# A change to a kernel

A Trainium2 kernel in Tile for eight cores. Each change is traced through the code before it is run; then its result is given, and at the end why.

## The inputs

From the reference program:

~~~python
D_MODEL = 2048
BATCH = 1
SEQ = 256
DEPTH = 1
GRID_W = 64
NA_HEADS = 16
NA_HEAD_DIM = 64
NA_WIDTH = NA_HEADS * NA_HEAD_DIM
WIN_ROWS = 8
WIN_COLS = 16
F_GROUPS = 4
F_GROUP_DIM = 256
F_WIDTH = F_GROUPS * F_GROUP_DIM
MIX_IN_WIDTH = 3 * NA_WIDTH + F_WIDTH
N_BRANCHES = 2
N_GROUPS = 4
EXPERTS_PER_GROUP = 8
N_EXPERTS = N_GROUPS * EXPERTS_PER_GROUP
TOP_K = 2
D_EXPERT = 512
EXPERT_BLOCK = 128
N_MOD = 6
EPS = 1e-6
NEG_INF = -1e30
kernel_name = 'hybrid_na_fnet_hmoe_encoder'
_drawn_inputs = setup_float32
def setup_float32(seed: int = 0) -> dict:
    key = jax.random.key(0)
    ks = jax.random.split(key, 24)
    L, D = DEPTH, D_MODEL
    return {
        'x': _normal(ks[0], (BATCH, SEQ, D), 1.0),
        'c': _normal(ks[1], (BATCH, D), 1.0),
        'norm1_g': 1.0 + _normal(ks[2], (L, D), 0.02),
        'norm2_g': 1.0 + _normal(ks[3], (L, D), 0.02),
        'ada_w': _normal(ks[4], (L, D, N_MOD * D), 0.5 * D ** -0.5),
        'ada_b': _normal(ks[5], (L, N_MOD * D), 0.02),
        'mix_in_w': _normal(ks[6], (L, D, MIX_IN_WIDTH), D ** -0.5),
        'na_rpb': _normal(ks[7], (L, NA_HEADS, 2 * WIN_ROWS - 1, 2 * WIN_COLS - 1), 0.1),
        'na_out_w': _normal(ks[8], (L, NA_WIDTH, D), NA_WIDTH ** -0.5),
        'fourier_out_w': _normal(ks[9], (L, F_WIDTH, D), F_WIDTH ** -0.5),
        'branch_gate_w': _normal(ks[10], (L, D, N_BRANCHES * D), D ** -0.5),
        'branch_gate_b': _normal(ks[11], (L, N_BRANCHES * D), 0.02),
        'mix_out_w': _normal(ks[12], (L, D, D), D ** -0.5),
        'router_group_w': _normal(ks[13], (L, D, N_GROUPS), D ** -0.5),
        'router_group_b': _normal(ks[14], (L, N_GROUPS), 0.01),
        'router_expert_w': _normal(ks[15], (L, D, N_EXPERTS), D ** -0.5),
        'router_expert_b': _normal(ks[16], (L, N_EXPERTS), 0.01),
        'expert_w_gate': _normal(ks[17], (L, N_EXPERTS, D, D_EXPERT), D ** -0.5),
        'expert_w_up': _normal(ks[18], (L, N_EXPERTS, D, D_EXPERT), D ** -0.5),
        'expert_w_down': _normal(ks[19], (L, N_EXPERTS, D_EXPERT, D), D_EXPERT ** -0.5),
        'final_g': 1.0 + _normal(ks[20], (D,), 0.02),
    }
def setup_float32(seed=0):
    import zlib
    import numpy as np
    out = dict(_drawn_inputs(seed))
    spreads = {}
    factors = {'norm1_g': 8.0,
     'norm2_g': 6.378,
     'ada_b': 3.294,
     'na_rpb': 8.0,
     'branch_gate_b': 8.0,
     'router_group_b': 8.0,
     'router_expert_b': 8.0,
     'final_g': 2.879}
    for name, (base, spread) in spreads.items():
        noise = np.random.default_rng([zlib.crc32(name.encode()), seed]).standard_normal(out[name].shape)
        drawn = base * np.exp(spread * noise) if base else spread * noise
        out[name] = jnp.asarray(drawn.astype(out[name].dtype))
    for name, factor in factors.items():
        out[name] = (out[name] * factor).astype(out[name].dtype)
    return out
def setup_inputs():
    return {k: jnp.asarray(v).astype(jnp.bfloat16) for k, v in setup_float32(0).items()}
~~~

## The kernel

This version passes the check below. Parts that the changes do not touch are left out, as marked.

~~~python
import ml_dtypes
import numpy as np
import concourse.bass as bass
from concourse.libnrt import PhysicalAddress
from concourse.replica_groups import get_dma_mask_from_physical, logical_to_physical_core_id
from concourse import mybir
C = ("core_a", "core_b", "hbm")
GROUPS = [list(range(8))]
BF, F16, F32 = mybir.dt.bfloat16, mybir.dt.float16, mybir.dt.float32
ACT = mybir.ActivationFunctionType
ALU = mybir.AluOpType
AX = mybir.AxisListType
ET = mybir.EngineType
EPS = 1e-6
D = 2048
CAP = 64
KB = 1024
def input_shard_spec():
    return {
        "na_rpb": (None, C, None, None),
        "na_out_w": (None, None, C),
        "fourier_out_w": (None, None, C),
        "mix_out_w": (None, None, C),
        "router_group_w": (None, C, None),
        "router_expert_w": (None, C, None),
        "expert_w_gate": (None, C, None, None),
        "expert_w_up": (None, C, None, None),
        "expert_w_down": (None, C, None, None),
    }
def _tables():
    col = np.arange(128) % 64
    cs = np.clip(col - 8, 0, 48)
    ok = (col[None, :64] >= cs[:, None]) & (col[None, :64] < cs[:, None] + 16)
    mask = np.where(ok, 0.0, -1e30).astype(np.float32)
    return mask[::-1].astype(ml_dtypes.bfloat16)
def kernel(tc, ins, outs):
# ... lines 37 to 40 left out
    SYNC = mybir.DependencyInfo(mybir.DependencyClass.Sync, mybir.DependencyReason.DATA)
    with (
        tc.sbuf_pool(name="big", bufs=1) as big,
        tc.sbuf_pool(name="ms", bufs=1) as ms,
        tc.tile_pool(name="dr", bufs=1, space=bass.MemoryType.DRAM) as drp,
        tc.psum_pool(name="pp", bufs=6) as pp,
        tc.psum_pool(name="pq", bufs=1) as pqp,
        tc.manual_schedule(),
    ):
        def bt(name, shape, dt, off):
            return big.tile(shape, dt, name=name, offset=off * KB)
        def mt(name, shape, dt):
            return ms.tile(shape, dt, name=name)
        npb = [0]
        def ps(shape, dt=F32):
            npb[0] += 1
            return pp.tile(shape, dt, name=f"ps{npb[0]}", tag="b")
# ... lines 58 to 76 left out
        def rsqrt_act(ss, n):
            nr[0] += 1
            y = mt(f"ry{nr[0]}", [128, n], F32)
            nc.scalar.activation(y[:], ss, ACT.Sqrt, scale=1.0 / D, bias=epc[:])
            nc.vector.reciprocal(y[:], y[:])
            return y
# ... lines 83 to 85 left out
        def wdma(o, i, depth=4, swap=False):
            n = o.shape[1] // 2
            for j, sl in enumerate((slice(0, n), slice(n, 2 * n))):
                src = i[:, bass.ds((other if j else side) * n, n)] if swap else i[:, sl]
                ins_ = nc.sync.dma_start(out=o[:, sl], in_=src)
                if len(hist) >= depth:
                    tc.add_manual_dep(ins_.ins, hist[-depth].ins.name, SYNC, reason="pace")
                hist.append(ins_)
        def kp(ap):
            return ap.rearrange("(k p) f -> p k f", p=128)
        def allgather(dst, src, pat):
            with tc.collective(replica_groups=GROUPS, shared_outs=[dst], sems=1) as cc:
                inc = cc.remote_dma_broadcast_einops(dst, src, remote_sem=cc.sems[0], repeat=pat)
                cc.wait_inc(cc.sems[0], inc, acquire=[dst])
# ... lines 100 to 117 left out
        pd = drp.tile([2, 1024], BF, name="pd")
# ... lines 119 to 127 left out
        ada = ins["ada_w"][0]
        def load256(name, src, off, swap=False):
            w = bt(name, [128, 16, 256], BF, off)
            src = kp(src)
            for hf in range(2):
                wdma(w[:, hf * 8:hf * 8 + 8, :], src[:, bass.ds((other if hf else side) * 8, 8) if swap else slice(hf * 8, hf * 8 + 8), :])
            return w
        def load_ada(name, piece, off):
            return load256(name, ada[:, bass.ds(pid * 256 + piece * D, 256)], off)
# ... lines 137 to 172 left out
        idf = mt("idf", [128, 128], F32)
        idb = mt("idb", [128, 128], BF)
        tab = mt("tab", [128, 512], F16)
        id16, rev16, tri16, one16 = (tab[:, 128 * i:128 * i + 128] for i in range(4))
        nc.vector.tensor_scalar(idb[:], t16[:, 0:128], t16[:, 128:129], None, ALU.is_equal)
        nc.vector.tensor_scalar(idf[:], t16[:, 0:128], t16[:, 128:129], None, ALU.is_equal)
        nc.vector.tensor_scalar(id16, t16[:, 0:128], t16[:, 128:129], None, ALU.is_equal)
# ... lines 180 to 194 left out
        pvb = ps([128, 48], BF)
        nc.tensor.transpose(pvb[:], vb[:], idb[0:48, 0:48])
        pva = ps([128, 128], BF)
        nc.tensor.transpose(pva[:], va[:], idb[:])
        vbt = mt("vbt", [128, 3, 16], F32)
        nc.vector.tensor_copy(vbt[:].rearrange("p a b -> p (a b)"), pvb[:])
# ... lines 201 to 207 left out
        for g in range(4):
            pt = ps([128, 4, 256], BF)
            for t in range(2):
                for a in range(4):
                    k = 4 * g + a
                    nc.tensor.transpose(pt[:, a, t * 128:t * 128 + 128], x[:, t, k * 128:k * 128 + 128], idb[:])
            xT.append(pt)
        rs = rsqrt_act(ss[:], 2)
# ... lines 216 to 239 left out
        def gemv_cols(wa, wb):
            p = ps([128, 4, 2])
            first = True
            for i, w in enumerate((wa, wb)):
                for k in range(16):
                    for j in range(2):
                        nc.tensor.matmul(p[:, i * 2 + j, :], w[:, k, j * 128:j * 128 + 128], chl[:, k, :],
                                         start=first, stop=(i == 1 and k == 15 and j == 1), skip_group_check=True)
                        first = False
            return p
        def mod_pair(p, dst, piece_sc, piece_sh, gain):
            m4 = mt(f"m4_{piece_sc}", [128, 2, 2], F32)
            nc.vector.tensor_reduce(m4[:].rearrange("p a b -> p (a b)"), p[:], AX.X, ALU.add)
            t2 = mt(f"m2_{piece_sc}", [128, 2], F32)
            nc.vector.tensor_tensor(t2[:], m4[:, 0, :], own[:, piece_sc, :], ALU.add)
            nc.vector.scalar_tensor_tensor(dst[:, 0:2], t2[:], 1.0, gain, ALU.add, ALU.mult)
            nc.vector.tensor_tensor(dst[:, 2:4], m4[:, 1, :], own[:, piece_sh, :], ALU.add)
        pg = gemv_cols(w_sc1, w_sh1)
        def scale_x(g):
            nc.vector.tensor_tensor(xr[:, bass.ds((other if g // 2 else side) * 8 + (g % 2) * 4, 4), :], xT[g][:], rsb[:].broadcast_to([128, 4, 256]), ALU.mult)
# ... lines 260 to 264 left out
        def warm(n, after=None):
            p = ps([128, 512])
            if after is not None:
                nc.tensor.matmul(p[:, 0:2], idf[:], after, start=True, stop=True)
            for i in range(n):
                nc.tensor.matmul(p[:], id16, tab[:], start=True, stop=True)
# ... lines 271 to 274 left out
        def make_h(hf):
            nc.vector.tensor_copy(modl[:, 4 * hf:4 * hf + 4, :], modall[:, bass.ds((other if hf else side) * 4, 4), :])
            for g in range(4 * hf, 4 * hf + 4):
                sl = slice(2 * g, 2 * g + 2)
                for a in range(2):
                    k = 2 * g + a
                    nc.vector.tensor_scalar(xr[:, k, :], xr[:, k, :], modl[:, g, a:a + 1], modl[:, g, 2 + a:3 + a], ALU.mult, ALU.add)
                nc.scalar.copy(hhi[:, sl, :], xr[:, sl, :])
        make_h(0)
        for g in range(4):
            sl = slice(2 * g, 2 * g + 2)
            eng = nc.vector if g >= 2 else nc.gpsimd
            eng.tensor_tensor(hlo[:, sl, :], xr[:, sl, :], hhi[:, sl, :], ALU.subtract)
        half = bass.ds((pid % 2) * 128, 128)
        for i in range(2):
# ... lines 290 to 296 left out
        block = tc.collective(replica_groups=GROUPS, shared_outs=[rqk[:], rvu[:], ag1_f], sems=3)
# ... lines 298 to 300 left out
        def proj(p, w, h, first, last):
            for k in range(8):
                for j in range(2):
                    nc.tensor.matmul(p[:, j, :], w[:, k, j * 128:j * 128 + 128], h[:, k, :], start=(first and k == 0 and j == 0),
                                     stop=(last and k == 7 and j == 1), skip_group_check=True)
        for k in range(8):
            for p, w in ((pq, wq), (pk, wk)):
                for j in range(2):
                    nc.tensor.matmul(p[:, j, :], w[:, k, j * 128:j * 128 + 128], hhi[:, k, :], start=(k == 0 and j == 0), stop=False, skip_group_check=True)
        proj(pq, wq, hlo, False, True)
        proj(pk, wk, hlo, False, True)
        sc = [ps([128, 2, 256]) for _ in range(2)]
        for h in range(2):
            for t in range(2):
                nc.tensor.matmul(sc[h][:, t, :], rev16, bm[:, h, 128 - 128 * t:384 - 128 * t], start=(t == 0), stop=False, skip_group_check=True)
        proj(pu, wu, hhi, True, True)
        for k in range(8):
            for t in range(2):
                nc.tensor.matmul(pv[:, t, :], hhi[:, k, t * 128:t * 128 + 128], wv[:, k, :], start=(k == 0 and t == 0), stop=(k == 7 and t == 1), skip_group_check=True)
        sqk = bt("sqk", [128, 2, 256], F32, 170)
        svu = bt("svu", [128, 768], F16, 174)
# ... lines 322 to 343 left out
        for t in range(2):
            for h in range(2):
                hs = slice(64 * h, 64 * h + 64)
                nc.tensor.matmul(sc[h][:, t, :], qk[hs, 0, t * 128:t * 128 + 128], qk[hs, 1, :], start=False, stop=True, skip_group_check=True)
        make_h(1)
        for h in range(2):
# ... lines 350 to 368 left out
        def gate(b, j):
            p = ps([128, 256])
            for k in range(16):
                nc.tensor.matmul(p[:], bg[b][:, k, j * 128:j * 128 + 128], hhi[:, k, :], start=(k == 0), stop=(k == 15))
            nc.scalar.activation(gt[:, b, j, :], p[:], ACT.Tanh, scale=0.5, bias=hb[:, b * 2 + j:b * 2 + j + 1])
        gate(0, 0)
        po = ps([128, 256])
        s1 = ms.tile([128, 2, 256], F16, name="s1", tag="s", bufs=2)
# ... lines 377 to 386 left out
        py = ps([128, 256])
# ... lines 388 to 394 left out
        for b, j in ((1, 0), (0, 1), (1, 1)):
            gate(b, j)
        gbc = mt("gbc", [128, 2, 256], F32)
        gbc = mt("gbc", [128, 2, 256], F32)
        grow = [None, None]
        def gemv_rows(w, i):
            p = ps([2, 256])
            for k in range(16):
                nc.tensor.matmul(p[:], chl[:, k, :], w[:, k, :], start=(k == 0), stop=(k == 15))
            grow[i] = bt(f"grow{i}", [2, 256], F32, 42 if i == 0 else 47)
            nc.vector.tensor_copy(grow[i][:], p[:])
        def gate_bcast(i, f):
            p = ps([128, 256])
            nc.tensor.matmul(p[:], onf[0:2, :], grow[i][:], start=True, stop=False)
            nc.tensor.matmul(p[:], one16[0:1, :], gb[:, i, :], start=False, stop=True)
            nc.scalar.mul(gbc[:, i, :], p[:], f)
        s2 = ms.tile([128, 2, 256], F16, name="s2", tag="s", bufs=2)
        ab = bt("ab", [128, 2, 256], F32, 40)
        for j in range(2):
            p = ps([128, 2, 256])
            for b in range(2):
                for r in range(8):
                    nc.tensor.matmul(p[:, b, :], wno[b][:, r, j * 128:j * 128 + 128], ag1[:, r, b, :], start=(r == 0), stop=(r == 7))
            nc.vector.scalar_tensor_tensor(ab[:], gt[:, :, j, :], 1.0, p[:], ALU.add, ALU.mult)
            nc.vector.tensor_tensor(s2[:, j, :], ab[:, 0, :], ab[:, 1, :], ALU.add)
        ag2 = bt("ag2", [128, 8, 2, 256], F16, 148)
        allgather(ag2[:].rearrange("p r a b -> p r (a b)"), s2[:].rearrange("p a b -> p (a b)"), "R p f -> S p R f")
        gemv_rows(w_g1, 0)
        gate_bcast(0, 0.5)
        pfr = ps([128, 292])
        nc.tensor.matmul(pfr[:], one16[0:1, :], frow[:], start=True, stop=True)
        nc.scalar.copy(frb[:], pfr[:])
        rp = mt("rp", [128, 79], F32)
        nc.vector.memset(rp[:, 78:79], 0.0)
        mod_pair(gemv_cols(w_sc2, w_sh2), rp[:, 74:78], 4, 3, own2[:, 1, :])
        x1 = mt("x1", [128, 2, 256], F32)
        px = ps([128, 2, 256])
        for t in range(2):
            for k in range(16):
                r, j = divmod(k, 2)
                nc.tensor.matmul(px[:, t, :], ag2[:, r, j, t * 128:t * 128 + 128], wout[:, k, :], start=(k == 0), stop=(k == 15))
        wrf = mt("wrf", [128, 2, 36], F32)
        nc.vector.tensor_copy(wrf[:], wr[:])
        pc0 = ps([36, 1])
        for j in range(2):
            nc.tensor.matmul(pc0[:], wrf[:, j, :], rp[:, 76 + j:77 + j], start=(j == 0), stop=(j == 1))
        nc.vector.tensor_copy(rp[0:36, 78:79], pc0[:])
        nc.vector.tensor_tensor(x1[:], px[:], gbc[:, 0:1, :].broadcast_to([128, 2, 256]), ALU.mult)
        nc.vector.tensor_tensor(x1[:], x1[:], xs[:], ALU.add)
        s3 = ms.tile([128, 512], F16, name="s3", tag="s", bufs=2)
        nc.vector.tensor_copy(s3[:], x1[:].rearrange("p t f -> p (t f)"))
        junk = bt("junk", [128, 256], F32, 47)
        for t in range(2):
            nc.scalar.activation(junk[:], x1[:, t, :], ACT.Square, accum_out=rp[:, 72 + t:73 + t])
        xaT = bt("xaT", [128, 2, 256], F32, 44)
        pt = ps([128, 2, 256])
        for j in range(2):
            for t in range(2):
                nc.tensor.transpose(pt[:, j, t * 128:t * 128 + 128], x1[:, t, j * 128:j * 128 + 128], idf[:])
            nc.vector.tensor_scalar(xaT[:, j, :], pt[:, j, :], rp[:, 74 + j:75 + j], None, ALU.mult)
        pl = ps([128, 2, 36])
        for t in range(2):
            for j in range(2):
                nc.tensor.matmul(pl[:, t, :], xaT[:, j, t * 128:t * 128 + 128], wrf[:, j, :], start=(j == 0), stop=(j == 1))
        nc.vector.tensor_copy(rp[:, 0:72], pl[:].rearrange("p t f -> p (t f)"))
        agx = bt("agx", [128, 8, 2, 256], F16, 156)
        agr = bt("agr", [128, 8, 79], F32, 164)
        agx_f = agx[:].rearrange("p r a b -> p r (a b)")
        with tc.collective(replica_groups=GROUPS, shared_outs=[agx_f, agr[:]], sems=2) as cc:
            i1 = cc.remote_dma_broadcast_einops(agx_f, s3[:], remote_sem=cc.sems[0], repeat="R p f -> S p R f")
            i2 = cc.remote_dma_broadcast_einops(agr[:], rp[:], remote_sem=cc.sems[1], repeat="R p f -> S p R f")
            cc.wait_inc(cc.sems[1], i2, acquire=[agr[:]])
            cc.wait_inc(cc.sems[0], i1, acquire=[agx_f])
        once = [168, 172, 176, 180]
        ring = list(range(0, 140, 4))
        ring = ring[:10] + ring[12:]
        nch = [0]
        def chunk(shape, src):
            i = nch[0]
            nch[0] += 1
            w = bt(f"ch{i}", shape, BF, once[i] if i < 4 else ring[(i - 4) % len(ring)])
            wdma(w[:], src)
            return w
        chunks = []
        for e in range(4):
            wg, wu_ = kp(ins["expert_w_gate"][0, e]), kp(ins["expert_w_up"][0, e])
            wd = ins["expert_w_down"][0, e].rearrange("(k p) f -> p k f", p=128)
            gu = []
            for kc in range(4):
                sl = slice(kc * 4, kc * 4 + 4)
                gu.append((chunk([128, 4, 512], wg[:, sl, :]), chunk([128, 4, 512], wu_[:, sl, :])))
            chunks.append((gu, [chunk([128, D], wd[:, f, :]) for f in range(4)]))
        S = mt("S", [128, 75], F32)
        nc.vector.tensor_reduce(S[:, 72:74], agr[:, :, 72:74].rearrange("p r f -> p f r"), AX.X, ALU.add)
        nc.vector.tensor_reduce(S[:, 74:75], agr[:, :, 78:79].rearrange("p r f -> p f r"), AX.X, ALU.add)
        scol = mt("scol", [36, 128], F32)
        nc.scalar.copy(scol[:], S[0:36, 74:75].broadcast_to([36, 128]))
        pcst = ps([128, 36])
        nc.tensor.matmul(pcst[:], scol[:], idf[0:36, 0:36], start=True, stop=True)
        nc.vector.tensor_reduce(S[:, 0:72], agr[:, :, 0:72].rearrange("p r f -> p f r"), AX.X, ALU.add)
        r2 = rsqrt(S[:, 72:74], 2)
        cst = mt("cst", [128, 36], F32)
        nc.vector.tensor_tensor(cst[:], pcst[:], rb, ALU.add)
        lg = mt("lg", [128, 2, 36], F32)
        for t in range(2):
            nc.vector.scalar_tensor_tensor(lg[:, t, :], S[:, t * 36:t * 36 + 36], r2[:, t:t + 1], cst[:], ALU.mult, ALU.add)
        gm = mt("gm", [128, 2], F32)
        nc.vector.tensor_reduce(gm[:], lg[:, :, 0:4], AX.X, ALU.max)
        def bc(ap, n):
            return ap.unsqueeze(2).broadcast_to([128, 2, n])
        oh = mt("oh", [128, 2, 4], F32)
        nc.vector.tensor_tensor(oh[:], lg[:, :, 0:4], bc(gm[:], 4), ALU.is_equal)
        ge = mt("ge", [128, 2, 4], F32)
        nc.vector.tensor_tensor(ge[:], lg[:, :, 0:4], bc(gm[:], 4), ALU.subtract)
        nc.scalar.activation(ge[:], ge[:], ACT.Exp)
        gz = mt("gz", [128, 2], F32)
        nc.vector.tensor_reduce(gz[:], ge[:], AX.X, ALU.add)
        nc.vector.tensor_scalar(oh[:], oh[:], -1.0, 1e30, ALU.add, ALU.mult)
        sel = mt("sel", [128, 2, 32], F32)
        for t in range(2):
            nc.vector.tensor_tensor(sel[:, t, :].rearrange("p (g e) -> p g e", g=4), lg[:, t, 4:36].rearrange("p (g e) -> p g e", g=4),
                                    oh[:, t, :].unsqueeze(2).broadcast_to([128, 4, 8]), ALU.add)
        m1 = mt("m1", [128, 2], F32)
        m2 = mt("m2", [128, 2], F32)
        o1 = mt("o1", [128, 2, 32], F32)
        o2 = mt("o2", [128, 2, 32], F32)
        nc.vector.tensor_reduce(m1[:], sel[:], AX.X, ALU.max)
        nc.vector.tensor_tensor(o1[:], sel[:], bc(m1[:], 32), ALU.is_equal)
        nc.vector.scalar_tensor_tensor(sel[:], o1[:], -1e30, sel[:], ALU.mult, ALU.add)
        nc.vector.tensor_reduce(m2[:], sel[:], AX.X, ALU.max)
        nc.vector.tensor_tensor(o2[:], sel[:], bc(m2[:], 32), ALU.is_equal)
        w2 = mt("w2", [128, 2], F32)
        w1 = mt("w1", [128, 2], F32)
        nc.vector.tensor_tensor(w2[:], m2[:], m1[:], ALU.subtract)
        nc.scalar.activation(w2[:], w2[:], ACT.Exp)
        nc.vector.scalar_tensor_tensor(w1[:], w2[:], 1.0, gz[:], ALU.add, ALU.mult)
        nc.vector.reciprocal(w1[:], w1[:])
        nc.vector.tensor_tensor(w2[:], w2[:], w1[:], ALU.mult)
        warm(10, gm[:])
        a2s = mt("a2s", [128, 8, 4], F32)
        nc.gpsimd.tensor_copy(a2s[:], agr[:, :, 74:78])
        mine = bass.ds(pid * 4, 4)
        s32 = mt("s32", [128, 2, 32], F32)
        nc.vector.tensor_tensor(s32[:], o1[:], o2[:], ALU.add)
        s32h = mt("s32h", [128, 2, 32], F16)
        nc.vector.tensor_copy(s32h[:], s32[:])
        pos = ps([128, 2, 32])
        nc.tensor.matmul(pos[:, 0, :], tri16, s32h[:, 0, :], start=True, stop=True)
        nc.tensor.matmul(pos[:, 1, :], one16, s32h[:, 0, :], start=True, stop=False)
        nc.tensor.matmul(pos[:, 1, :], tri16, s32h[:, 1, :], start=False, stop=True)
        pcnt = ps([1, 32])
        for t in range(2):
            nc.tensor.matmul(pcnt[:], one16[:, 0:1], s32h[:, t, :], start=(t == 0), stop=(t == 1))
        poss = mt("poss", [128, 2, 4], F32)
        nc.vector.tensor_copy(poss[:], pos[:, :, mine])
        sr = mt("sr", [128, 2, 4], F32)
        nc.vector.tensor_tensor(sr[:], s32[:, :, mine], bc(r2[:], 4), ALU.mult)
        G = bt("G", [128, 2, 4, CAP], F16, 148)
        for t in range(2):
            for e in range(4):
                nc.vector.tensor_scalar(G[:, t, e, :], iota, poss[:, t, e:e + 1], sr[:, t, e:e + 1], ALU.is_equal, ALU.mult)
        pc = mt("pc", [128, 2, 2, 32], F16)
        nc.vector.tensor_copy(pc[:, 0], pos[:])
        c2 = mt("c2", [128, 2, 32], F32)
        nc.gpsimd.tensor_tensor(c2[:], o1[:], bc(w1[:], 32), ALU.mult)
        c3 = mt("c3", [128, 2, 32], F32)
        nc.gpsimd.tensor_tensor(c3[:], o2[:], bc(w2[:], 32), ALU.mult)
        nc.gpsimd.tensor_tensor(pc[:, 1], c2[:], c3[:], ALU.add)
        xg = bt("xg", [128, 16, 4 * CAP], BF, 140)
        for g in range(8):
            p = ps([128, 2, 4 * CAP])
            for a in range(2):
                for t in range(2):
                    nc.tensor.matmul(p[:, a, :], agx[:, g, t, a * 128:a * 128 + 128], G[:, t].rearrange("p e s -> p (e s)"), start=(t == 0), stop=(t == 1))
            for a in range(2):
                if a:
                    nc.scalar.activation(xg[:, 2 * g + a, :], p[:, a, :], ACT.Identity, scale=agr[:, g, 74 + a:75 + a], bias=agr[:, g, 76 + a:77 + a])
                else:
                    nc.vector.tensor_scalar(xg[:, 2 * g + a, :], p[:, a, :], agr[:, g, 74 + a:75 + a], agr[:, g, 76 + a:77 + a], ALU.mult, ALU.add)
        most = mt("most", [1, 1], mybir.dt.int32)
        nc.vector.tensor_reduce(most[:], pcnt[:], AX.X, ALU.max)
        pcT = bt("pcT", [128, 2, 256], F16, 164)
        nc.vector.memset(pcT[:], 0.0)
        pt = ps([32, 2, 256], F16)
        for i in range(2):
            for t in range(2):
                nc.tensor.transpose(pt[:, i, t * 128:t * 128 + 128], pc[:, i, t, :], id16)
        nc.vector.tensor_copy(pcT[0:32], pt[:])
        E = bt("E", [128, 32, 64], F16, 152)
        nc.gpsimd.tensor_copy(E[:], id16[:, 0:32].unsqueeze(2).broadcast_to([128, 32, 64]))
        CmT = bt("CmT", [128, 16, 256], F16, 176)
        def build_combine(pr):
            for r in range(8):
                e0 = 4 * r + 2 * pr
                p = ps([128, 2, 256])
                nc.tensor.matmul(p[:].rearrange("p a b -> p (a b)"), E[:, e0:e0 + 2, :].rearrange("p a b -> p (a b)"),
                                 pcT[:].rearrange("p a b -> p (a b)"), start=True, stop=True)
                pw = bt(f"pw{e0}", [128, 256], F32, 165 + r % 2)
                nc.scalar.copy(pw[:], p[:, 1, :])
                nc.vector.scalar_tensor_tensor(CmT[:, 2 * r + pr, :], p[:, 0, :], ioc, pw[:], ALU.is_equal, ALU.mult)
        recv = [bt(f"recv{i}", [128, 8, 256], BF, 168 + 4 * i) for i in range(2)]
        moe = pqp.tile([128, 2, 512], F32, name="moe")
        zer = mt("zer", [128, 256], BF)
        nc.gpsimd.memset(zer[:], 0.0)
        for h in range(2):
            nc.tensor.matmul(moe[:, h, 0:256], idb[:], zer[:], start=True, stop=True)
        def exchange(lo, hi, pr):
            dst = recv[pr][lo:hi]
            with tc.collective(replica_groups=GROUPS, shared_outs=[dst], sems=1) as cc:
                inc = cc.remote_dma_broadcast_einops(dst, Y[pr][lo:hi, :].rearrange("p (s f) -> p s f", s=8), remote_sem=cc.sems[0], rearrange="R p S f -> S p R f")
                cc.wait_inc(cc.sems[0], inc, acquire=[dst])
        Y = []
        def beyond_capacity():
            cwm = mt("cwm", [128, 2, 4], F32)
            banks = [ps([128, 2, 256]) for _ in range(4)]
            nc.vector.scalar_tensor_tensor(cwm[:], poss[:], float(CAP), pc[:, 1, :, mine], ALU.is_ge, ALU.mult)
            dgr = bt("dgr", [128, 2, 128], F16, 46)
            for t in range(2):
                nc.vector.tensor_scalar(dgr[:, t, :], idf[:], r2[:, t:t + 1], None, ALU.mult)
            xt = bt("xt", [128, 16, 256], BF, 52)
            for g in range(8):
                p = banks[g % 4]
                for a in range(2):
                    for t in range(2):
                        nc.tensor.matmul(p[:, a, t * 128:t * 128 + 128], agx[:, g, t, a * 128:a * 128 + 128], dgr[:, t, :], start=True, stop=True)
                for a in range(2):
                    nc.vector.tensor_scalar(xt[:, 2 * g + a, :], p[:, a, :], a2s[:, g, a:a + 1], a2s[:, g, 2 + a:3 + a], ALU.mult, ALU.add)
            acc = bt("acc", [128, 2, D], F32, 60)
            nc.vector.memset(acc[:], 0.0)
            nw = [0]
            def wload(shape, src):
                w = bt(f"ov{nw[0]}", shape, BF, 76 + 4 * (nw[0] % 3))
                nw[0] += 1
                nc.gpsimd.dma_start(out=w[:], in_=src)
                return w
            for e in range(4):
                srcs = [kp(ins["expert_w_gate"][0, e]), kp(ins["expert_w_up"][0, e])]
                oth = bt(f"oth{e}", [128, 2, 256], F32, 40)
                oac = bt(f"oac{e}", [128, 4, 256], BF, 44)
                for i in range(2):
                    for kc in range(4):
                        for gi in range(2):
                            w = wload([128, 4, 256], srcs[gi][:, kc * 4:kc * 4 + 4, i * 256:i * 256 + 256])
                            for kk in range(4):
                                for f in range(2):
                                    nc.tensor.matmul(banks[gi][:, f, :], w[:, kk, f * 128:f * 128 + 128], xt[:, kc * 4 + kk, :],
                                                     start=(kc == 0 and kk == 0 and f == 0), stop=(kc == 3 and kk == 3), skip_group_check=True)
                    nc.scalar.activation(oth[:], banks[0][:], ACT.Tanh, scale=0.5)
                    nc.vector.scalar_tensor_tensor(oth[:], oth[:], 1.0, banks[0][:], ALU.add, ALU.mult)
                    nc.vector.scalar_tensor_tensor(oac[:, 2 * i:2 * i + 2, :], oth[:], 0.5, banks[1][:], ALU.mult, ALU.mult)
                wdsrc = kp(ins["expert_w_down"][0, e])
                for c in range(4):
                    w = wload([128, 4, 512], wdsrc[:, :, c * 512:c * 512 + 512])
                    for t in range(2):
                        p = banks[2 + t][:].rearrange("p a b -> p (a b)")
                        for f in range(4):
                            nc.tensor.matmul(p, oac[:, f, t * 128:t * 128 + 128], w[:, f, :], start=(f == 0), stop=(f == 3))
                        a = acc[:, t, c * 512:c * 512 + 512]
                        nc.vector.scalar_tensor_tensor(a, p, cwm[:, t, e:e + 1], a, ALU.mult, ALU.add)
            snd = bt("snd", [128, 8, 2, 256], BF, 52)
            for t in range(2):
                nc.vector.tensor_copy(snd[:, :, t, :], acc[:, t, :].rearrange("p (s f) -> p s f", s=8))
            rcv = bt("rcv", [128, 8, 512], BF, 76)
            with tc.collective(replica_groups=GROUPS, shared_outs=[rcv[:]], sems=1) as cc:
                inc = cc.remote_dma_broadcast_einops(rcv[:], snd[:].rearrange("p s a b -> p s (a b)"), remote_sem=cc.sems[0], rearrange="R p S f -> S p R f")
                cc.wait_inc(cc.sems[0], inc, acquire=[rcv[:]])
            for t in range(2):
                for r in range(8):
                    for h in range(2):
                        nc.tensor.matmul(moe[:, h, t * 128:t * 128 + 128], idb[:], rcv[:, r, t * 256 + h * 128:t * 256 + h * 128 + 128], start=False, stop=False, skip_group_check=True)
        def combine(lo, hi, pr):
            for t in range(2):
                for r in range(8):
                    for h in range(2):
                        nc.tensor.matmul(moe[:, h, t * 128:t * 128 + 128], CmT[lo:hi, 2 * r + pr, t * 128:t * 128 + 128], recv[pr][lo:hi, r, h * 128:h * 128 + 128],
                                         start=False, stop=False, skip_group_check=True)
        dup = bt("dup", [64, 8, 256], F16, 164)
        for e in range(4):
            gu, wd = chunks[e]
            p = ps([128, 8, CAP])
            for kc in range(4):
                for gi in range(2):
                    w = gu[kc][gi]
                    for kk in range(4):
                        for f in range(4):
                            nc.tensor.matmul(p[:, gi * 4 + f, :], w[:, kk, f * 128:f * 128 + 128], xg[:, kc * 4 + kk, e * CAP:(e + 1) * CAP],
                                             start=(kc == 0 and gi == 0 and kk == 0 and f == 0), stop=(kc == 3 and gi == 1 and kk == 3 and f == 3), skip_group_check=True)
            th = ms.tile([128, 4, CAP], F32, name=f"th{e}", tag="th", bufs=2)
            act = ms.tile([128, 4, CAP], BF, name=f"act{e}", tag="act", bufs=2)
            nc.scalar.activation(th[:], p[:, 0:4, :], ACT.Tanh, scale=0.5)
            nc.vector.scalar_tensor_tensor(th[:], th[:], 1.0, p[:, 0:4, :], ALU.add, ALU.mult)
            nc.vector.scalar_tensor_tensor(act[:], th[:], 0.5, p[:, 4:8, :], ALU.mult, ALU.mult)
            if e == 2:
                w_g2 = bt("w_g2", [128, 16, 256], BF, 52)
                g2src = kp(ada[:, bass.ds(pid * 256 + 5 * D, 256)])
                for hf in range(2):
                    wdma(w_g2[:, hf * 8:hf * 8 + 8, :], g2src[:, hf * 8:hf * 8 + 8, :])
                combine(0, 128, 0)
            if e == 3:
                combine(0, 64, 1)
            if e < 2:
                build_combine(e)
            lo = 64 * (e % 2)
            if e == 2:
                nc.vector.tensor_copy(dup[:], CmT[64:128].rearrange("p (r i) t -> p r i t", i=2)[:, :, 1, :])
            if e % 2 == 0:
                Y.append(bt(f"Y{e // 2}", [128, D], BF, 148 + 2 * e))
            py = [ps([128, 512]) for _ in range(2)]
            for f in range(4):
                for c in range(2):
                    for h in range(2):
                        cc = 2 * h + c
                        w = wd[f][:, cc * 512:cc * 512 + 512]
                        if e == 3:
                            w = wd[f][:, c * 1024:c * 1024 + 1024].rearrange("p (s h f) -> p s h f", s=4, h=2)[:, :, h, :]
                        nc.tensor.matmul(py[c][64 * h:64 * h + 64, :], act[:, f, :], w, start=(f == 0), stop=(f == 3))
            if e == 0:
                cnt = nc.values_load(most[0:1, 0:1], min_val=0, max_val=256)
            if e == 1:
                with tc.If(cnt > CAP):
                    beyond_capacity()
            if e == 3:
                yc = bt("yc", [128, 8, 128], BF, 148)
                nc.vector.tensor_copy(yc[:, 0:4, :], py[0][:].rearrange("p (s f) -> p s f", s=4))
                nc.scalar.copy(yc[:, 4:8, :], py[1][:].rearrange("p (s f) -> p s f", s=4))
                rc = bt("rc", [128, 8, 128], BF, 168)
                with tc.collective(replica_groups=GROUPS, shared_outs=[rc[:]], sems=1) as cc:
                    inc = cc.remote_dma_broadcast_einops(rc[:], yc[:], remote_sem=cc.sems[0], rearrange="R p S f -> S p R f")
                    cc.wait_inc(cc.sems[0], inc, acquire=[rc[:]])
                continue
            for c in range(2):
                for h in range(2):
                    cc = 2 * h + c
                    dst = Y[e // 2][lo:lo + 64, cc * 512:cc * 512 + 512]
                    if c:
                        nc.scalar.copy(dst, py[c][64 * h:64 * h + 64, :])
                    else:
                        nc.vector.tensor_copy(dst, py[c][64 * h:64 * h + 64, :])
            if e:
                exchange(*((0, 128, 0), (0, 64, 1))[e - 1])
        fa = [bt(f"fa{t}", [128, 8, 129], F32, 140 + 5 * t) for t in range(2)]
        for t in range(2):
            nc.gpsimd.memset(fa[t][:], 0.0)
        nc.scalar.activation(dum[:], epc[:], ACT.Sqrt)
        pg2 = ps([128, 256])
        nc.tensor.matmul(pg2[:], one16[0:1, :], gb[:, 1, :], start=True, stop=False)
        for k in range(16):
            nc.tensor.matmul(pg2[:], chl[:, k, 0:1].broadcast_to([128, 128]), w_g2[:, k, :], start=False, stop=(k == 15))
        nc.scalar.copy(gbc[:, 1, :], pg2[:])
        for t in range(2):
            for i in range(8):
                for h in range(2):
                    c = dup[:, i, t * 128:t * 128 + 128] if h == 0 else CmT[64:128, 2 * i + 1, t * 128:t * 128 + 128]
                    nc.tensor.matmul(moe[:, h, t * 128:t * 128 + 128], c, rc[64 * h:64 * h + 64, i, :],
                                     start=False, stop=(i == 7), skip_group_check=True)
        junk2 = bt("junk2", [128, 256], F32, 158)
        x2 = bt("x2", [128, 2, 256], F32, 156)
        fs = [mt(f"fs{t}", [128, 129], F32) for t in range(2)]
        for t in range(2):
            for h in range(2):
                sl = slice(128 * h, 128 * h + 128)
                nc.vector.tensor_tensor(x2[:, t, sl], moe[:, h, t * 128:t * 128 + 128], gbc[:, 1, sl], ALU.mult)
            nc.vector.tensor_tensor(x2[:, t, :], x2[:, t, :], x1[:, t, :], ALU.add)
            nc.scalar.activation(junk2[:], x2[:, t, :], ACT.Square, accum_out=fs[t][:, 128:129])
            nc.vector.tensor_tensor(fs[t][:, 0:128].bitcast(BF), x2[:, t, :], fgb, ALU.mult)
        with tc.collective(replica_groups=GROUPS, shared_outs=[fa[0][:], fa[1][:]], sems=2) as cc:
            for arm in tc.SwitchCoreId([ET.Pool]):
                rank = arm.logical % 8
                phys = [logical_to_physical_core_id(arm.logical - rank + r, arm.node_id_4, trn_type="TRN2") for r in range(8)]
                masks = [get_dma_mask_from_physical(ph, phys[0]) for ph in phys]
                to = PhysicalAddress.from_phys(phys[0])
                for t in range(2):
                    cc.remote_dma(fa[t][:, rank, :], fs[t][:], remote_sem=cc.sems[t], pid=to.pnc, routing_id=to.rid, dma_engine_mask=masks[rank])
                if rank == 0:
                    for t in range(2):
                        cc.wait_inc(cc.sems[t], sum(m.bit_count() for m in masks), acquire=[fa[t][:]])
        ot = bt("ot", [128, 2, 8, 256], BF, 160)
        for t in range(2):
            sf = mt(f"sf{t}", [128, 1], F32)
            nc.vector.tensor_reduce(sf[:], fa[t][:, :, 128:129].rearrange("p r t -> p t r"), AX.X, ALU.add)
            sf = rsqrt_act(sf[:], 1)
            for hf in range(2):
                sl = slice(4 * hf, 4 * hf + 4)
                nc.vector.tensor_scalar(ot[:, t, sl], fa[t][:].bitcast(BF)[:, sl, 0:256], sf[:], None, ALU.mult)
                nc.sync.dma_start(out=out[0, t * 128:t * 128 + 128, hf * 1024:hf * 1024 + 1024], in_=ot[:, t, sl].rearrange("p r f -> p (r f)"))
~~~

## The check

Each version is built for the chip and then run in the instruction-level simulator with its race detector on. The run must end, and the outputs must be finite and agree with the reference within bounds. A version can fail by a data race, a semaphore race, a deadlock, NaN or inf, wrong values, a read of memory that it has not written, or a refusal by the build. The simulator fills memory that was never written with NaN and refuses most reads of bytes that still belong to an earlier tile. Tile gives a tile its slot at its first write; tiles of one tag take their slots in the order in which the code first writes them, while other ready work may be reordered; a deadlock over slots is found when the kernel is built.

## Change 1, to the kernel above

~~~diff
--- before.py
+++ after.py
@@ -593,11 +593,12 @@
                 nc.scalar.copy(pw[:], p[:, 1, :])
                 nc.vector.scalar_tensor_tensor(CmT[:, 2 * r + pr, :], p[:, 0, :], ioc, pw[:], ALU.is_equal, ALU.mult)
         recv = [bt(f"recv{i}", [128, 8, 256], BF, 168 + 4 * i) for i in range(2)]
-        moe = pqp.tile([128, 2, 512], F32, name="moe")
+        moe = [[pqp.tile([128, 128], F32, name=f"moe{h}")[:] for h in range(2)], [ps([128, 128])[:] for h in range(2)]]
         zer = mt("zer", [128, 256], BF)
         nc.gpsimd.memset(zer[:], 0.0)
-        for h in range(2):
-            nc.tensor.matmul(moe[:, h, 0:256], idb[:], zer[:], start=True, stop=True)
+        for t in range(2):
+            for h in range(2):
+                nc.tensor.matmul(moe[t][h], idb[:], zer[:, 0:128], start=True, stop=True)
         def exchange(lo, hi, pr):
             dst = recv[pr][lo:hi]
             with tc.collective(replica_groups=GROUPS, shared_outs=[dst], sems=1) as cc:
@@ -606,14 +607,14 @@
         Y = []
         def beyond_capacity():
             cwm = mt("cwm", [128, 2, 4], F32)
-            banks = [ps([128, 2, 256]) for _ in range(4)]
+            banks = [ps([128, 2, 256]) for _ in range(2)]
             nc.vector.scalar_tensor_tensor(cwm[:], poss[:], float(CAP), pc[:, 1, :, mine], ALU.is_ge, ALU.mult)
             dgr = bt("dgr", [128, 2, 128], F16, 46)
             for t in range(2):
                 nc.vector.tensor_scalar(dgr[:, t, :], idf[:], r2[:, t:t + 1], None, ALU.mult)
             xt = bt("xt", [128, 16, 256], BF, 52)
             for g in range(8):
-                p = banks[g % 4]
+                p = banks[g % 2]
                 for a in range(2):
                     for t in range(2):
                         nc.tensor.matmul(p[:, a, t * 128:t * 128 + 128], agx[:, g, t, a * 128:a * 128 + 128], dgr[:, t, :], start=True, stop=True)
@@ -646,7 +647,7 @@
                 for c in range(4):
                     w = wload([128, 4, 512], wdsrc[:, :, c * 512:c * 512 + 512])
                     for t in range(2):
-                        p = banks[2 + t][:].rearrange("p a b -> p (a b)")
+                        p = banks[t][:].rearrange("p a b -> p (a b)")
                         for f in range(4):
                             nc.tensor.matmul(p, oac[:, f, t * 128:t * 128 + 128], w[:, f, :], start=(f == 0), stop=(f == 3))
                         a = acc[:, t, c * 512:c * 512 + 512]
@@ -661,12 +662,12 @@
             for t in range(2):
                 for r in range(8):
                     for h in range(2):
-                        nc.tensor.matmul(moe[:, h, t * 128:t * 128 + 128], idb[:], rcv[:, r, t * 256 + h * 128:t * 256 + h * 128 + 128], start=False, stop=False, skip_group_check=True)
+                        nc.tensor.matmul(moe[t][h], idb[:], rcv[:, r, t * 256 + h * 128:t * 256 + h * 128 + 128], start=False, stop=False, skip_group_check=True)
         def combine(lo, hi, pr):
             for t in range(2):
                 for r in range(8):
                     for h in range(2):
-                        nc.tensor.matmul(moe[:, h, t * 128:t * 128 + 128], CmT[lo:hi, 2 * r + pr, t * 128:t * 128 + 128], recv[pr][lo:hi, r, h * 128:h * 128 + 128],
+                        nc.tensor.matmul(moe[t][h], CmT[lo:hi, 2 * r + pr, t * 128:t * 128 + 128], recv[pr][lo:hi, r, h * 128:h * 128 + 128],
                                          start=False, stop=False, skip_group_check=True)
         dup = bt("dup", [64, 8, 256], F16, 164)
         for e in range(4):
@@ -745,7 +746,7 @@
             for i in range(8):
                 for h in range(2):
                     c = dup[:, i, t * 128:t * 128 + 128] if h == 0 else CmT[64:128, 2 * i + 1, t * 128:t * 128 + 128]
-                    nc.tensor.matmul(moe[:, h, t * 128:t * 128 + 128], c, rc[64 * h:64 * h + 64, i, :],
+                    nc.tensor.matmul(moe[t][h], c, rc[64 * h:64 * h + 64, i, :],
                                      start=False, stop=(i == 7), skip_group_check=True)
         junk2 = bt("junk2", [128, 256], F32, 158)
         x2 = bt("x2", [128, 2, 256], F32, 156)
@@ -753,7 +754,7 @@
         for t in range(2):
             for h in range(2):
                 sl = slice(128 * h, 128 * h + 128)
-                nc.vector.tensor_tensor(x2[:, t, sl], moe[:, h, t * 128:t * 128 + 128], gbc[:, 1, sl], ALU.mult)
+                nc.vector.tensor_tensor(x2[:, t, sl], moe[t][h], gbc[:, 1, sl], ALU.mult)
             nc.vector.tensor_tensor(x2[:, t, :], x2[:, t, :], x1[:, t, :], ALU.add)
             nc.scalar.activation(junk2[:], x2[:, t, :], ACT.Square, accum_out=fs[t][:, 128:129])
             nc.vector.tensor_tensor(fs[t][:, 0:128].bitcast(BF), x2[:, t, :], fgb, ALU.mult)
~~~

### Trace

1. The hunks in order.
 (a) `moe` changes from one `[128, 2, 512]` F32 tile in `pqp` to a 2x2 list of APs. Row t=0 has two `[128, 128]` tiles, `moe0` and `moe1`, in `pqp`; row t=1 has two `ps([128, 128])` tiles of tag `b`.
 (b) Zeroing becomes four matmuls of 128 columns instead of two of 256.
 (c) `banks` shrinks from 4 tiles to 2.
 (d) The `xt` loop uses `banks[g % 2]`.
 (e) The down projection uses `banks[t]` instead of `banks[2 + t]`.
 (f) The overflow accumulation, `combine`, the last-expert matmuls and the `x2` read index `moe[t][h]`.

2. PSUM space. `pp` has `bufs=6` with tag `b`, which is 6 banks. The old `moe` was 2 x 512 x 4 = 4096 bytes per partition, or 2 banks, so the passing kernel fills all 8 banks and `pqp` has no room for another tag. The new `moe0` and `moe1` have separate names, as the `mt` tiles do, and each is 512 bytes padded to one bank. That is 2 banks in `pqp`, and the total stays 8. Each `[128, 128]` tile of tag `b` takes one existing 2 KiB slot. No bank is added.

3. Are the tag `b` slots enough while the two t=1 tiles live? They are first written by the zeroing matmuls and last read by the `x2` loop, so 4 slots remain between. Before the zeroing, `pos` is read into `poss` and `pc`, `pcnt` into `most`, the `xg` banks into `xg`, and the transposes `pt` into `pcT`. All these readers stand earlier in the code and none waits on `moe`. The two slots therefore come free.

4. The expert loop by hand with 4 free slots.
 - e=0: `p` takes 1 slot and is read into `th` and `act`. `build_combine(0)` then writes eight tiles in turn, each read by `nc.scalar.copy` and the `scalar_tensor_tensor` of its own trip, with no reader that needs a later tile. Next, `py` takes 2, read by the `dst` copies.
 - e=1: `p`, then eight combine tiles, then `py` x2, which stay live across the `If` because their copies come after it.
 - e=2: `p`, `combine(0, 128, 0)` which allocates nothing, then `py` x2.
 - e=3: `p`, then `py` x2, read into `yc`, then `pg2` takes 1.
 The peak outside the `If` is 2 `py` plus the next `p`, 3 of 4. Does a cyclic slot order matter here? Slots are taken from those that are free at the first write, so the two long-lived tiles only reduce the supply.

5. Inside the `If` at e=1: 2 `moe` tiles, 2 `py`, and `banks` 2 make 6 of 6. The earlier form had 2 `py` and 4 `banks`, also 6. Had `banks` stayed at 4, the sum would be 8 and the build would find a cycle; the line `banks = [ps([128, 2, 256]) for _ in range(2)]` closes that. The e=1 `p` and all combine tiles have their readers before the `If`, so nothing else holds a slot that only later code releases.

6. Does halving `banks` break the data in the overflow body? In the `xt` loop, g=0 writes `banks[0]`, g=1 `banks[1]`, g=2 `banks[0]` again. The two `tensor_scalar` reads of g=0 precede g=2's matmuls in code, so Tile orders the overwrite after them. The last trips, g=6 and g=7, are read before the gate matmuls of the first expert. Every one of the four matmuls in a trip has `start=True` on its own 128 columns and nothing accumulates, so the cleared bits do no harm.

7. Gate and up use `banks[0]` and `banks[1]`. Each first matmul (kc=0, kk=0, f=0) clears its own bank; f=1 then finds its bits clear and overwrites. For i=0, `oth` and `oac[:, 0:2]` read both banks before i=1 restarts them. After i=1, `oac[:, 2:4]` is the last reader. Only then does the down projection with c=0, t=0 write `banks[0]`. That matmul needs `oac[:, f, ...]` for f=0..3, which exists only after the gate and up banks have been read, so the reuse is ordered by data as well.
 For c=0..3 each `p` has its first matmul with `start=(f == 0)` over all 512 columns and is read into `acc` before the next c. The next expert's gate begins after c=3 is read. No value in `banks` is needed twice.

8. Initial values and written bits of `moe`. For t, h in turn, `idb[:]` with `zer[:, 0:128]` writes all 128 partitions and 128 columns with `start=True`. `zer` is `[128, 256]` and memset on GpSimd before; bytes 0..255 of each row are in range. The Trainium skill's PSUM page says that `start` clears the bits of the whole bank over the quadrants written and sets them on the columns written. Each new tile has its own bank, so no zeroing clears another's bits, and the columns 0..127 end with bits set and data 0. The later matmuls all have `start=False` and add.

9. Can a tag `b` neighbour clear the t=1 bits? Two live tiles never share a bank, since each is padded to one, and the t=1 tiles stay live until `x2`. A `start=True` in `p`, `py` or `banks` clears bits in its own bank only.

10. Indices. In `combine`, the stationary `CmT[lo:hi, 2 * r + pr, t * 128:t * 128 + 128]` gives 128 output rows for token half t, and `recv[pr][lo:hi, r, h * 128:...]` gives 128 columns. The output `moe[t][h]` is `[128, 128]`, matching. The overflow matmul takes `rcv` columns t*256 + h*128, up to 384 + 128 = 512, matching `[128, 8, 512]`. The last matmuls use `c` of 128 columns and `rc[64 * h:64 * h + 64, i, :]` of 128. The old location `moe[:, h, t * 128:...]` maps one to one to the new one, so every sum has the same terms.

11. Row tiles: for h=1 the last matmuls use partitions 64..127 as contraction rows, for h=0 partitions 0..63. The skill's PSUM page warns that different row tiles must not write one bank at once. The interleaved h=0 and h=1 go to `moe[t][0]` and `moe[t][1]`, two separate banks for either t. In bank `moe[t][1]` the earlier `combine(0, 64, 1)` used rows 0..63, but the last matmuls need `rc`, whose exchange comes from `yc`, made from `py` of e=3. Those `py` matmuls stand after `combine(0, 64, 1)` on the same queue, and matmuls complete in program order, so the wait for `rc` covers it.

12. The `x2` read: `tensor_tensor` has one PSUM operand, `moe[t][h]`, and `gbc` in SBUF, legal for VectorE. With t=0, VectorE reads `moe0` and `moe1` while TensorE may still write the t=1 tiles. Those are different banks, so no collision arises; the old layout shared a bank there. For t=1 the read depends on that tile's last matmul, i=7.

13. Weighing. No semaphore, SBUF offset or collective changes. The riskiest new access is the pair of long-lived tag `b` tiles against the slots inside the `If`, exactly 6 of 6, closed by `range(2)` in `banks`. The remaining doubt is the slot bookkeeping across the `If`, where no slack is left, as before. No fault was found, and the forecast is that the version passes.

Verdict before the run: it passes the check (chance of passing: 87 in 100).

### Result

The version passed the check.

## Why change 1 passed

A near version deadlocked:

~~~text
concourse.bass_interp.DeadlockException: Deadlock detected!
Tile ps73_3707 (needed by I-3705, BassTileConditionalBlock from kernel.py::715) is waiting for a slot of tag 'b' of pool 'pp' (bufs=6); only 4 of that tag's slots are held (by ps49_3293, ps50_3294, ps71_3687, ps72_3688), but this control-flow block can't start until as many are free as its body uses.
If the tiles on a line above must be live at the same time, raise bufs= for their tag or give some of them another tag.
Core 0, ins I-4670, InstTensorCopy from kernel.py::733 deadlocked waiting for instruction I-3705, BassTileConditionalBlock from kernel.py::715 to start in instruction I-4670
[cut]
~~~

From that version to this one:

~~~diff
--- before.py
+++ after.py
@@ -608,5 +608,5 @@
         def beyond_capacity():
             cwm = mt("cwm", [128, 2, 4], F32)
-            banks = [ps([128, 2, 256]) for _ in range(4)]
+            banks = [ps([128, 2, 256]) for _ in range(2)]
             nc.vector.scalar_tensor_tensor(cwm[:], poss[:], float(CAP), pc[:, 1, :, mine], ALU.is_ge, ALU.mult)
             dgr = bt("dgr", [128, 2, 128], F16, 46)
@@ -615,5 +615,5 @@
             xt = bt("xt", [128, 16, 256], BF, 52)
             for g in range(8):
-                p = banks[g % 4]
+                p = banks[g % 2]
                 for a in range(2):
                     for t in range(2):
@@ -648,5 +648,5 @@
                     w = wload([128, 4, 512], wdsrc[:, :, c * 512:c * 512 + 512])
                     for t in range(2):
-                        p = banks[2 + t][:].rearrange("p a b -> p (a b)")
+                        p = banks[t][:].rearrange("p a b -> p (a b)")
                         for f in range(4):
                             nc.tensor.matmul(p, oac[:, f, t * 128:t * 128 + 128], w[:, f, :], start=(f == 0), stop=(f == 3))
~~~

The easiest place to break is tag `b` of `pp` (`bufs=6`) at `tc.If(cnt > CAP)`. The change adds two tiles to that tag, `moe[1][0]` and `moe[1][1]`, written by the zeroing matmuls and last read by the `x2` loop. At e=1 two `py` tiles are live as well, because their copies to `dst` stand after the `If`. That makes 4 held, and `range(2)` in `banks` uses the other 2, so the sum is 6 of 6.

The near version kept `range(4)`. Its message says the block waits because "only 4 of that tag's slots are held" and it "can't start until as many are free as its body uses". Counting the `ps` calls on from a `moe` pair `ps49` and `ps50`, the `py` pair of e=1 comes out as `ps71` and `ps72` and the first of `banks` as `ps73`, just as the message names them. The four holders are therefore the two `moe` and the two `py` tiles, so 2 were free where 4 were needed. I-4670, an `InstTensorCopy`, waited for the block I-3705; its line, 18 below the `tc.If`, is the `py` copy `nc.vector.tensor_copy(dst, py[c][64 * h:64 * h + 64, :])`, which frees a slot only after the block. The rule comes from the message. In the original kernel `moe` lay in `pqp`, so 2 `py` plus 4 `banks` fitted.

Two `banks` suffice by the code: the four matmuls of each g trip have `start=True`, and the readers of the gate and up banks stand before the down projection in the code, so Tile orders its writes after those reads. Whether the checked run took the overflow branch is not shown.

On a chip. No chip run of this version is shown, and a pass in the simulator leaves that open.

The trace in hindsight. The forecast was right. Step 5 decided it: 2 `moe`, 2 `py` and 2 `banks` make 6, and 4 `banks` would make 8, which the near run confirms as a deadlock.

Step 7 is false in "No value in `banks` is needed twice": the gate values in `banks[0]` are read twice, by the `ACT.Tanh` activation and by the following `scalar_tensor_tensor`. Both reads precede the reuse, so its conclusion stands. Step 7 also errs in "the reuse is ordered by data as well": the first down matmuls into `banks[0]`, f=0 and f=1, need only `oac[:, 0:2]`, which i=0 wrote, so nothing in their operands waits for the i=1 gate values to be read. What orders them is Tile's rule that a write follows the earlier reads of the same tile.

Step 2 rested partly on a guess that `moe0` and `moe1` get separate slots by name, as the `mt` tiles do; the pass settles that, and also the slot doubt left open in step 13.

To carry over. When a change moves long-lived tiles into a shared PSUM tag, add every tile of that tag that is live across a `tc.If` to the number of other tiles of the tag that its body uses, and compare the sum with `bufs`. If the body is cut to fit, check that each reused tile has had its last read before the next write.
